# Sample-token value products in the attention pair loop: issue order of the per-batch matmuls and the steps that hold them

A Trainium2 kernel in raw Bass, reviewed for correctness before it was run.

## The reference

~~~python
import math
import jax, jax.numpy as jnp
from jax import lax
import numpy as np
D_MODEL = 1024
BATCH = 1
SEQ = 1024
DEPTH = 2
DEC_BATCH = 8
DEC_SEQ = 4
PAST_LEN = 4096
PAGE_SIZE = 128
N_EVEN = (DEPTH + 1) // 2
N_ODD = DEPTH // 2
CONV_CH_A = D_MODEL // 2
CONV_CH_B = D_MODEL // 2
IN_AB = 2 * CONV_CH_A + 3 * CONV_CH_B
KA = 31
KB = 3
KF = 3
HEAD_DIM = 64
N_HEADS = D_MODEL // HEAD_DIM
D_FF = ((8 * D_MODEL // 3 + 255) // 256) * 256
BRANCHES = ((128, 1), (512, 4), (2048, 16))
MAX_WINDOW = 2048
Q_BLOCK = 128
RMS_EPS = 1e-6
LN_EPS = 1e-5
kernel_name = "hybrid_conformerconv_shortconv_dilatedswa_convffn_step"
def rms_norm(x, g):
    xf = x.astype(jnp.float32)
    y = xf * lax.rsqrt(jnp.mean(xf * xf, axis=-1, keepdims=True) + RMS_EPS)
    return (y * g.astype(jnp.float32)).astype(x.dtype)
def causal_dwconv(x, state, w):
    k = w.shape[0]
    xp = jnp.concatenate([state.astype(x.dtype), x], axis=1)
    y = lax.conv_general_dilated(xp, w.astype(x.dtype)[:, None, :], (1,), 'VALID',
                                 dimension_numbers=('NWC', 'WIO', 'NWC'),
                                 feature_group_count=x.shape[-1])
    return y, xp[:, xp.shape[1] - (k - 1):]
def conv_mixers(h, st_a, st_b, w_in, wa, ba, lg, lb, wb, w_out):
    z = h @ w_in
    ca, cb = CONV_CH_A, CONV_CH_B
    glu = z[..., :ca] * jax.nn.sigmoid(z[..., ca:2 * ca])
    a, st_a_new = causal_dwconv(glu, st_a, wa)
    af = (a + ba.astype(a.dtype)).astype(jnp.float32)
    mu = jnp.mean(af, axis=-1, keepdims=True)
    var = jnp.mean(jnp.square(af - mu), axis=-1, keepdims=True)
    an = (af - mu) * lax.rsqrt(var + LN_EPS) * lg.astype(jnp.float32) + lb.astype(jnp.float32)
    a_out = (an * jax.nn.sigmoid(an)).astype(h.dtype)
    o = 2 * ca
    gate_b = z[..., o:o + cb]
    gate_c = z[..., o + cb:o + 2 * cb]
    x_t = z[..., o + 2 * cb:o + 3 * cb]
    cbo, st_b_new = causal_dwconv(gate_c * x_t, st_b, wb)
    b_out = gate_b * cbo
    y = jnp.concatenate([a_out, b_out], axis=-1) @ w_out
    return y, st_a_new, st_b_new
def conv_ffn(h, st, w_in, wc, w_down):
    z = h @ w_in
    g, st_new = causal_dwconv(z[..., :D_FF], st, wc)
    return (jax.nn.silu(g) * z[..., D_FF:]) @ w_down, st_new
def alibi_slopes():
    return jnp.asarray(2.0 ** (-8.0 * np.arange(1, N_HEADS + 1) / N_HEADS), dtype=jnp.float32)
def qkv_split(h, w_qkv):
    b, t, _ = h.shape
    z = (h @ w_qkv).reshape(b, t, 3, N_HEADS, HEAD_DIM)
    return z[:, :, 0], z[:, :, 1], z[:, :, 2]
def dilated_branch_prompt(q, k, v, steps, dil, slopes):
    bsz, s_len, nh, hd = q.shape
    sd = s_len // dil
    qb = math.gcd(sd, Q_BLOCK)
    nb = sd // qb
    qf = q.astype(jnp.float32).reshape(bsz, nb, qb, dil, nh, hd)
    pad = ((0, 0), (steps, 0), (0, 0), (0, 0), (0, 0))
    kp = jnp.pad(k.astype(jnp.float32).reshape(bsz, sd, dil, nh, hd), pad)
    vp = jnp.pad(v.astype(jnp.float32).reshape(bsz, sd, dil, nh, hd), pad)
    start = jnp.arange(nb) * qb
    idx = start[:, None] + jnp.arange(qb + steps)[None, :]
    kb = kp[:, idx]
    vb = vp[:, idx]
    s = jnp.einsum('bnirhc,bnjrhc->bnrhij', qf, kb) * (1.0 / math.sqrt(hd))
    ii = jnp.arange(qb)[:, None]
    jj = jnp.arange(qb + steps)[None, :]
    rel = ii + steps - jj
    valid = (rel >= 0) & (rel <= steps) & ((start[:, None, None] + jj - steps) >= 0)[:, :, :]
    bias = -slopes[:, None, None] * (dil * rel).astype(jnp.float32)[None]
    s = jnp.where(valid[None, :, None, None], s + bias, -jnp.inf)
    m = jnp.max(s, axis=-1, keepdims=True)
    p = jnp.exp(s - m)
    l = jnp.sum(p, axis=-1)
    o = jnp.einsum('bnrhij,bnjrhc->bnirhc', p, vb)
    lt = jnp.transpose(l, (0, 1, 4, 2, 3))
    o = (o / lt[..., None]).reshape(bsz, s_len, nh, hd)
    lse = (jnp.transpose(m[..., 0], (0, 1, 4, 2, 3)) + jnp.log(lt)).reshape(bsz, s_len, nh)
    return o, lse
def dilated_branch_sample(q, kc, vc, buf_len, steps, dil, slopes):
    t = q.shape[1]
    hd = q.shape[-1]
    msteps = jnp.arange(steps + 1)
    idx = buf_len + jnp.arange(t)[:, None] - dil * msteps[None, :]
    valid = idx >= 0
    idxc = jnp.maximum(idx, 0)
    kg = kc.astype(jnp.float32)[:, idxc]
    vg = vc.astype(jnp.float32)[:, idxc]
    s = jnp.einsum('bthc,btmhc->bhtm', q.astype(jnp.float32), kg) * (1.0 / math.sqrt(hd))
    s = s - slopes[:, None, None] * (dil * msteps).astype(jnp.float32)[None, None, :]
    s = jnp.where(valid[None, None], s, -jnp.inf)
    m = jnp.max(s, axis=-1, keepdims=True)
    p = jnp.exp(s - m)
    l = jnp.sum(p, axis=-1)
    lt = jnp.transpose(l, (0, 2, 1))
    o = jnp.einsum('bhtm,btmhc->bthc', p, vg) / lt[..., None]
    lse = jnp.transpose(m[..., 0], (0, 2, 1)) + jnp.log(lt)
    return o, lse
def merge_branches(outs, lses):
    w = jax.nn.softmax(jnp.stack(lses, axis=0), axis=0)
    return jnp.sum(w[..., None] * jnp.stack(outs, axis=0), axis=0)
def dilated_attention_prompt(q, k, v, slopes):
    outs, lses = [], []
    for window, dil in BRANCHES:
        o, l = dilated_branch_prompt(q, k, v, window // dil, dil, slopes)
        outs.append(o)
        lses.append(l)
    return merge_branches(outs, lses)
def dilated_attention_sample(q, kc, vc, buf_len, slopes):
    outs, lses = [], []
    for window, dil in BRANCHES:
        o, l = dilated_branch_sample(q, kc, vc, buf_len, window // dil, dil, slopes)
        outs.append(o)
        lses.append(l)
    return merge_branches(outs, lses)
def setup_inputs(seed: int = 0) -> dict:
    key = jax.random.key(seed)
    ks = jax.random.split(key, 24)
    win_len = min(MAX_WINDOW, PAST_LEN)
    f32 = jnp.float32
    nrm = lambda k, shape, scale: jax.random.normal(k, shape, f32) * scale
    return {
        "x_prompt": nrm(ks[0], (BATCH, SEQ, D_MODEL), 1.0),
        "x_sample": nrm(ks[1], (DEC_BATCH, DEC_SEQ, D_MODEL), 1.0),
        "state_conv_a": nrm(ks[2], (N_EVEN, DEC_BATCH, KA - 1, CONV_CH_A), 0.5),
        "state_conv_b": nrm(ks[3], (N_EVEN, DEC_BATCH, KB - 1, CONV_CH_B), 1.0),
        "cache_k": nrm(ks[4], (N_ODD, DEC_BATCH, win_len, N_HEADS, HEAD_DIM), 1.0),
        "cache_v": nrm(ks[5], (N_ODD, DEC_BATCH, win_len, N_HEADS, HEAD_DIM), 1.0),
        "state_ffn": nrm(ks[6], (DEPTH, DEC_BATCH, KF - 1, D_FF), 1.0),
        "g_mix": 1.0 + nrm(ks[7], (DEPTH, D_MODEL), 0.02),
        "g_ffn": 1.0 + nrm(ks[8], (DEPTH, D_MODEL), 0.02),
        "g_final": 1.0 + nrm(ks[9], (D_MODEL,), 0.02),
        "w_in_ab": nrm(ks[10], (N_EVEN, D_MODEL, IN_AB), D_MODEL ** -0.5),
        "conv_a_w": nrm(ks[11], (N_EVEN, KA, CONV_CH_A), KA ** -0.5),
        "conv_a_b": nrm(ks[12], (N_EVEN, CONV_CH_A), 0.02),
        "ln_a_g": 1.0 + nrm(ks[13], (N_EVEN, CONV_CH_A), 0.02),
        "ln_a_b": nrm(ks[14], (N_EVEN, CONV_CH_A), 0.02),
        "conv_b_w": nrm(ks[15], (N_EVEN, KB, CONV_CH_B), KB ** -0.5),
        "w_out_ab": nrm(ks[16], (N_EVEN, CONV_CH_A + CONV_CH_B, D_MODEL), (CONV_CH_A + CONV_CH_B) ** -0.5),
        "w_qkv": nrm(ks[17], (N_ODD, D_MODEL, 3 * N_HEADS * HEAD_DIM), D_MODEL ** -0.5),
        "w_o": nrm(ks[18], (N_ODD, N_HEADS * HEAD_DIM, D_MODEL), (N_HEADS * HEAD_DIM) ** -0.5),
        "w_ffn_in": nrm(ks[19], (DEPTH, D_MODEL, 2 * D_FF), D_MODEL ** -0.5),
        "conv_f_w": nrm(ks[20], (DEPTH, KF, D_FF), KF ** -0.5),
        "w_down": nrm(ks[21], (DEPTH, D_FF, D_MODEL), D_FF ** -0.5),
    }
def reference(x_prompt, x_sample, state_conv_a, state_conv_b, cache_k, cache_v, state_ffn,
              g_mix, g_ffn, g_final, w_in_ab, conv_a_w, conv_a_b, ln_a_g, ln_a_b, conv_b_w, w_out_ab,
              w_qkv, w_o, w_ffn_in, conv_f_w, w_down):
    slopes = alibi_slopes()
    bp, bs = x_prompt.shape[0], x_sample.shape[0]
    buf_len = cache_k.shape[2]
    hp, hs = x_prompt, x_sample
    pa, sa, pb, sb, pk, sk, pv, sv, pf, sf = [], [], [], [], [], [], [], [], [], []
    for layer in range(DEPTH):
        i = layer // 2
        xn_p = rms_norm(hp, g_mix[layer])
        xn_s = rms_norm(hs, g_mix[layer])
        if layer % 2 == 0:
            za = jnp.zeros((bp, KA - 1, CONV_CH_A), hp.dtype)
            zb = jnp.zeros((bp, KB - 1, CONV_CH_B), hp.dtype)
            yp, na, nb_ = conv_mixers(xn_p, za, zb, w_in_ab[i], conv_a_w[i], conv_a_b[i],
                                      ln_a_g[i], ln_a_b[i], conv_b_w[i], w_out_ab[i])
            ys, ma, mb = conv_mixers(xn_s, state_conv_a[i], state_conv_b[i], w_in_ab[i], conv_a_w[i],
                                     conv_a_b[i], ln_a_g[i], ln_a_b[i], conv_b_w[i], w_out_ab[i])
            pa.append(na)
            pb.append(nb_)
            sa.append(ma)
            sb.append(mb)
        else:
            q, k, v = qkv_split(xn_p, w_qkv[i])
            att = dilated_attention_prompt(q, k, v, slopes)
            yp = att.reshape(bp, hp.shape[1], N_HEADS * HEAD_DIM).astype(hp.dtype) @ w_o[i]
            keep = min(MAX_WINDOW, k.shape[1])
            pk.append(k[:, k.shape[1] - keep:])
            pv.append(v[:, v.shape[1] - keep:])
            qs, ks_, vs_ = qkv_split(xn_s, w_qkv[i])
            kc = jnp.concatenate([cache_k[i].astype(ks_.dtype), ks_], axis=1)
            vc = jnp.concatenate([cache_v[i].astype(vs_.dtype), vs_], axis=1)
            att_s = dilated_attention_sample(qs, kc, vc, buf_len, slopes)
            ys = att_s.reshape(bs, hs.shape[1], N_HEADS * HEAD_DIM).astype(hs.dtype) @ w_o[i]
            sk.append(kc[:, kc.shape[1] - buf_len:])
            sv.append(vc[:, vc.shape[1] - buf_len:])
        hp = hp + yp
        hs = hs + ys
        zf = jnp.zeros((bp, KF - 1, D_FF), hp.dtype)
        fp, nfp = conv_ffn(rms_norm(hp, g_ffn[layer]), zf, w_ffn_in[layer], conv_f_w[layer], w_down[layer])
        fs, nfs = conv_ffn(rms_norm(hs, g_ffn[layer]), state_ffn[layer], w_ffn_in[layer], conv_f_w[layer], w_down[layer])
        hp = hp + fp
        hs = hs + fs
        pf.append(nfp)
        sf.append(nfs)
    y_prompt = rms_norm(hp, g_final)
    y_sample = rms_norm(hs, g_final)
    p_conv_a = jnp.stack(pa)
    s_conv_a = jnp.stack(sa)
    p_conv_b = jnp.stack(pb)
    s_conv_b = jnp.stack(sb)
    p_k = jnp.stack(pk)
    s_k = jnp.stack(sk)
    p_v = jnp.stack(pv)
    s_v = jnp.stack(sv)
    p_ffn = jnp.stack(pf)
    s_ffn = jnp.stack(sf)
    return (y_prompt, y_sample, p_conv_a, s_conv_a, p_conv_b, s_conv_b, p_k, s_k, p_v, s_v, p_ffn, s_ffn)
_drawn_inputs = setup_inputs
def setup_inputs(seed=0):
    import zlib
    import numpy as np
    out = dict(_drawn_inputs(seed))
    spreads = {}
    factors = {'g_final': 23.479, 'conv_a_b': 3.507, 'ln_a_g': 17.732, 'ln_a_b': 43.495, 'g_ffn': 2.796}
    for name, (base, spread) in spreads.items():
        noise = np.random.default_rng([zlib.crc32(name.encode()), seed]).standard_normal(out[name].shape)
        drawn = base * np.exp(spread * noise) if base else spread * noise
        out[name] = __import__('jax').numpy.asarray(drawn.astype(out[name].dtype))
    for name, factor in factors.items():
        out[name] = (out[name] * factor).astype(out[name].dtype)
    return out
~~~

## The kernel before

This version passed the check below.

Parts that the change does not touch are left out, as marked.

~~~python
from contextlib import ExitStack
import numpy as np
import concourse.bass as bass
from concourse import mybir
F32 = mybir.dt.float32
F32R = mybir.dt.float32r
ALU = mybir.AluOpType
ACT = mybir.ActivationFunctionType
ds = bass.ds
P = 128
D = 1024
KD = D // P
NP_, NB, NQ = 1024, 8, 4
NS = NB * NQ
T = NP_ + NS
NT, TS = 3, T // 3
CA = 4
KA, KB, KF = 31, 3, 3
PAD = KA - 1
DFF = 2816
NJ = DFF // P
NG = NJ // 2
NH, HD = 16, 64
NPAIR = NH // 2
PAST = 2048
NKEY = 896
KT_TILES = NKEY // P
NKEYS = NKEY + NS
MASKED = -1.0e30
BRANCHES = ((128, 1), (512, 4), (2048, 16))
LN_EPS, RMS_EPS = 1e-5, 1e-6
KEPT = PAST - NQ
U_IN, U_OUT, U_FFN, U_QKV, U_WO = 0, 20, (28, 126), 94, 118
NUNITS = 192
MIX_ORDER = []
for _c in range(CA):
    MIX_ORDER += [("s", _c), ("a", _c)]
for _c in range(CA):
    MIX_ORDER += [("C", _c), ("X", _c), ("G", _c)]
def plan_uses():
    first, last, named, n = {}, {}, {}, 0
    def unit(u, k=1):
        nonlocal n
        first[u], last[u] = n, n + k - 1
        n += k
    def name(key, k=1):
        nonlocal n
        named[key] = n
        n += k
    unit(0)
    for u in range(1, 20):
        unit(u)
    name("ln_mean")
    name("ln_var")
    for u in range(20, 28):
        unit(u)
    for layer in range(2):
        if layer == 1:
            name("stats2")
            for p in range(NPAIR):
                for x in range(3):
                    unit(U_QKV + 3 * p + x)
                name(("vrows", p))
                name(("scores", p), 16)
            for m in range(KD):
                unit(U_WO + m)
        u = U_FFN[layer]
        unit(u)
        for x in range(1, 4):
            unit(u + x)
        u += 4
        for _g in range(1, NG):
            for x in range(4):
                unit(u + x)
            for x in range(2):
                unit(u + 4 + x, 4)
            u += 6
        for x in range(2):
            unit(u + x, 4)
    name("stats4")
    return first, last, named
FIRST, LAST, NAMED = plan_uses()
BLOCKS = ((0, 7), (0, 0), (1, 7), (1, 0), (0, 6), (0, 1), (1, 6), (1, 1),
          (0, 5), (0, 2), (1, 5), (1, 2), (0, 4), (1, 4), (0, 3), (1, 3))
SAMPLE_STEPS = {9: (0, 1, 2), 11: (3, 4, 5), 14: (6, 7)}
SQ0 = {0: 0, "ln": 8, 1: 12, 2: 20, 3: 28, 4: 36}
def at(base, i, step):
    return base if i is None else i * step + base
def build(nc, xT, wstream, par, ident_d, ones_d, stA, stB, stF, kv, wtab, sbias, cache_k, cache_v,
          h_spill, o_y, o_pA, o_sA, o_pB, o_sB, o_kT, o_vT, o_sk, o_sv, o_pF, o_sF):
    base0 = (nc.sbuf_base + 31) // 32 * 32
    with ExitStack() as ctx:
        def place(name, shape, dt, off):
            size = int(np.prod(shape[1:])) * 4
            return nc.alloc_sbuf_tensor_at(name, shape, dt, offset=off), off + (size + 31) // 32 * 32
        def sem(name):
            return ctx.enter_context(nc.semaphore(name))
        off = base0
        H0 = off
        h, off = place("h", [P, KD, T], F32, off)
        X0 = off
        xs, off = place("xs", [P, 2, KD, T], F32R, off)
        M0 = off
        hid, off = place("hid", [P, 2, 2, 2, T], F32R, off)
        w_raw, off = place("w_raw", [P, 3, 1024], F32, off)
        w_sp, off = place("w_sp", [P, 3, 2, 1024], F32R, off)
        T0 = off
        rst, off = place("rst", [P, T], F32, off)
        ident, off = place("ident", [P, P], F32, off)
        ones, off = place("ones", [P, P], F32, off)
        NPAR = par.shape[1]
        pt, off = place("pt", [P, NPAR], F32, off)
        eps, off = place("eps", [P, 4], F32, off)
        T1 = off
        BS, off = place("BS", [P, CA, NB, KB - 1 + NQ], F32, off)
        pa_st, off = place("pa_st", [P, CA, PAD], F32, off)
        pb_st, off = place("pb_st", [P, CA, KB - 1], F32, off)
        sx, off = place("sx", [P, NJ, NB, KF - 1 + NQ], F32, off)
        pf_st, off = place("pf_st", [P, NJ, KF - 1], F32, off)
        g3, off = place("g3", [P, PAD + T], F32, off)
        spare, off = place("spare", [P, T], F32, off)
        AS, off = place("AS", [P, CA, NB, PAD + NQ], F32, off)
        tmp, off = place("tmp", [P, T], F32, off)
        sil, off = place("sil", [P, PAD + T], F32, off)
        acc, off = place("acc", [P, T], F32, off)
        prod, off = place("prod", [P, 2, NB, KA], F32, off)
        assert off <= nc.sbuf_usable_end
        gbuf = g3
        g0, o2 = place("g0", [P, PAD + T], F32, M0)
        g1, o2 = place("g1", [P, PAD + T], F32, o2)
        g2, o2 = place("g2", [P, PAD + T], F32, o2)
        cb, o2 = place("cb", [P, CA, T], F32, o2)
        assert o2 <= M0 + 2 * 2 * 2 * T * 4
        G = [g0, g1, g2, g3]
        Y = [spare[:, :], g0[:, PAD:], g1[:, PAD:], g2[:, PAD:]]
        att, _ = place("att", [P, KD, T], F32, M0)
        neg_s, o2 = place("neg_s", [P, 3, 1024], F32, H0)
        kvr, o2 = place("kvr", [P, 4, NKEY], F32, o2)
        vrow, o2 = place("vrow", [P, 8, P], F32, o2)
        so, o2 = place("so", [P, 2, P], F32, o2)
        vnew, o2 = place("vnew", [NS, P], F32, o2)
        nmx, o2 = place("nmx", [P, 16], F32, o2)
        lsum, o2 = place("lsum", [P, 2, 16], F32, o2)
        snm, o2 = place("snm", [64, 8], F32, o2)
        assert o2 <= X0
        wt, o2 = place("wt", [P, 2, 1024], F32, T1)
        QT, o2 = place("QT", [P, T], F32, o2)
        KT, o2 = place("KT", [P, T], F32, o2)
        VT, o2 = place("VT", [P, T], F32, o2)
        pT, o2 = place("pT", [P, 8, P], F32, o2)
        spT, o2 = place("spT", [P, 8, 88], F32, o2)
        qb, o2 = place("qb", [P, 8 * 72], F32, o2)
        qa, o2 = place("qa", [P, 64], F32, o2)
        sps, o2 = place("sps", [64, NKEYS], F32, o2)
        assert o2 <= nc.sbuf_usable_end
        reg = [ctx.enter_context(nc.psum_tensor(f"reg{i}", [P, 3, 512], F32)) for i in range(2)]
        ob = ctx.enter_context(nc.psum_tensor("ob", [P, 2, 512], F32))
        def region(use):
            return reg[use % 2][:, :, 0:TS]
        def tok(ap):
            return ap.rearrange("p (s t) -> p s t", s=NT)
        cols, c0 = {}, 0
        for key, n in (("g", 5 * KD), ("wa", CA * KA), ("ba", CA), ("lg", CA), ("lb", CA), ("wb", CA * KB),
                       ("wf", 2 * NJ * KF)):
            cols[key] = c0
            c0 += n
        def pc(key, idx):
            return pt[:, cols[key] + idx:cols[key] + idx + 1]
        def pc_dyn(key, idx):
            return pt[:, ds(idx + cols[key], 1)] if not isinstance(idx, int) else pc(key, idx)
        par_in, ident_in, st_in, sx_in = (sem(s) for s in ("par_in", "ident_in", "st_in", "sx_in"))
        h_in = [sem(f"h_in{i}") for i in range(4)]
        w_in = [sem(f"w_in{i}") for i in range(3)]
        kv_in = [sem(f"kv_in{i}") for i in range(4)]
        wt_in = [sem(f"wt_in{i}") for i in range(2)]
        sb_in, h_back, kv_out = sem("sb_in"), sem("h_back"), sem("kv_out")
        copied, st_out, ff_out, y_out = sem("copied"), sem("st_out"), sem("ff_out"), sem("y_out")
        w_hi, w_lo = sem("w_hi"), sem("w_lo")
        full, free = sem("region_full"), sem("region_free")
        x_hi, x_lo = sem("x_hi"), sem("x_lo")
        sq_ok, sum_ok, st_full, std_ok = (sem(s) for s in ("sq_ok", "sum_ok", "st_full", "std_ok"))
        sig_ok, glu_ok, ysum_ok, ycen_ok, yn_ok = (sem(s) for s in ("sig_ok", "glu_ok", "ysum_ok", "ycen_ok", "yn_ok"))
        pads_ok = sem("pads_ok")
        sigr_ok, cr_ok, cb_ok, cbr_ok = (sem(s) for s in ("sigr_ok", "cr_ok", "cb_ok", "cbr_ok"))
        conv_ok, silu_ok, silr_ok, hist_ok = (sem(s) for s in ("conv_ok", "silu_ok", "silr_ok", "hist_ok"))
        hid_hi, hid_lo = sem("hid_hi"), sem("hid_lo")
        y_ok = sem("y_ok")
        q_ok, ss_full, ss_free = sem("q_ok"), sem("ss_full"), sem("ss_free")
        kv_used, exp_ok, p_ok, pt_full, pt_a, pt_b, pv_ok, o_free = (
            sem(s) for s in ("kv_used", "exp_ok", "p_ok", "pt_full", "pt_a", "pt_b", "pv_ok", "o_free"))
        sp_exp, sp_ok, spt_full, spt_ok = (sem(s) for s in ("sp_exp", "sp_ok", "spt_full", "spt_ok"))
        so_ok, so_full, so_free = (sem(s) for s in ("so_ok", "so_full", "so_free"))
        v_chain, a_chain, g_chain = sem("v_chain"), sem("a_chain"), sem("g_chain")
        class Chain:
            def __init__(self, eng, s):
                self.eng, self.s, self.n = eng, s, 0
            def __call__(self, ins):
                ins.then_inc(self.s, 1)
                self.n += 1
                self.eng.wait_ge(self.s, self.n)
            def restart(self):
                self.eng.sem_clear(self.s)
                self.n = 0
        def in_unit(L, g, x):
            return U_FFN[L] + (x if g == 0 else 6 * g - 2 + x)
# ... lines 206 to 236 left out
        def h_ready(eng, s, m):
# ... lines 238 to 243 left out
            else:
                L = 0 if s == 2 else 1
# ... lines 246 to 249 left out
        def _(sp):
# ... lines 251 to 312 left out
            def kv_item(p, x):
                src = kv[ds(p, 1), x].rearrange("a p c -> (a p) c")
                sp.dma_start(kvr[:, x % 4, :], src).then_inc(kv_in[x % 4], 16)
            r0 = FIRST[U_QKV]
            with sp.Fori(0, NPAIR) as p:
                sp.wait_ge(so_free, p + 1)
                for x in range(16):
# ... lines 320 to 326 left out
                    if x >= 4:
                        sp.wait_ge(kv_used, p * 16 + (x - 3))
                    kv_item(p, x)
                sp.wait_ge(free, p * 20 + (r0 + 4 + 15))
# ... lines 331 to 358 left out
            sp.wait_ge(y_out, 16 * KD)
        @block.tensor
        def _(pe):
            def open_use(r, i=None, step=24):
                if i is not None or r >= 2:
                    pe.wait_ge(free, at(r - 1, i, step))
            def in_proj(u, r, i=None, ustep=12, rstep=24, x_at=None, order=range(KD), part=range(KD), midway=None):
                pe.wait_ge(w_lo, at(u + 1, i, ustep))
                open_use(r, i, rstep)
                out = region(r)
                w = w_sp[:, u % 3]
                for n in part:
# ... lines 371 to 373 left out
                    if x_at is not None:
                        pe.wait_ge(x_lo, x_at + n + 1)
                    for wh, xh in ((0, 0), (0, 1), (1, 0)):
                        for t in range(NT):
                            mm = nc.tensor.matmul(out[:, t, :], w[:, wh, k * P:(k + 1) * P],
                                                  xs[:, xh, k, t * TS:(t + 1) * TS],
                                                  start=(n == 0 and wh + xh == 0), stop=(n == KD - 1 and wh == 1))
                if KD - 1 in part:
                    mm.then_inc(full, 1)
            def down_proj(u, r, par_g, i=None):
                pe.wait_ge(w_lo, at(u + 1, i, 12))
                w = w_sp[:, u % 3]
                for m in range(4):
                    open_use(r + m, i)
                    out = region(r + m)
                    for kk in range(2):
                        for wh, xh in ((0, 0), (0, 1), (1, 0)):
                            for t in range(NT):
                                mm = nc.tensor.matmul(out[:, t, :], w[:, wh, kk * 512 + m * P:kk * 512 + (m + 1) * P],
                                                      hid[:, par_g, kk, xh, t * TS:(t + 1) * TS],
                                                      start=(kk == 0 and wh + xh == 0), stop=(kk == 1 and wh == 1))
                    mm.then_inc(full, 1)
            def column_means(r, ready, src):
                pe.wait_ge(*ready)
                open_use(r)
                for t in range(NT):
                    mm = nc.tensor.matmul(region(r)[:, t, :], ones[:, :], src[:, t * TS:(t + 1) * TS],
                                          start=True, stop=True)
                mm.then_inc(full, 1)
            def first_units(s, n, u, x_at):
                in_proj(u, FIRST[u], x_at=x_at)
                pe.wait_ge(sum_ok, SQ0[s] + KD)
                for x in range(2):
                    mm = nc.tensor.matmul(ob[:, x, :], ones[:, :], acc[:, 512 * x:512 * x + 512], start=True, stop=True)
                mm.then_inc(st_full, 1)
                def sample_tokens():
                    pe.wait_ge(std_ok, n - 1)
                    nc.tensor.matmul(ob[:, 0, 0:NS], ones[:, :], acc[:, NP_:], start=True, stop=True).then_inc(st_full, 1)
                in_proj(u + 1, FIRST[u + 1], midway=sample_tokens)
            pe.wait_ge(ident_in, 32)
            first_units(0, 2, 0, 0)
            with pe.Fori(0, 3) as i:
                for x in range(6):
                    in_proj(2 + x, FIRST[2 + x], i, 6, 6)
            mix = (4, 5, 6, 7, 0, 1, 2, 3)
            column_means(NAMED["ln_mean"], (ysum_ok, 1), acc)
            in_proj(U_OUT, FIRST[U_OUT], x_at=KD, order=mix, part=range(4))
            column_means(NAMED["ln_var"], (sum_ok, SQ0["ln"] + CA), acc)
            in_proj(U_OUT + 1, FIRST[U_OUT + 1], order=mix, part=range(4))
            in_proj(U_OUT, FIRST[U_OUT], x_at=KD, order=mix, part=range(4, 8))
            in_proj(U_OUT + 1, FIRST[U_OUT + 1], order=mix, part=range(4, 8))
            for m in range(2, KD):
                in_proj(U_OUT + m, FIRST[U_OUT + m], order=mix)
            def ffn(L):
                s, e = (1, 2) if L == 0 else (3, 5)
                first_units(s, (5, 8)[L], in_unit(L, 0, 0), e * KD)
                for x in range(2, 4):
                    in_proj(in_unit(L, 0, x), FIRST[in_unit(L, 0, x)])
                def down(g, i):
                    pe.wait_ge(hid_lo, at(NJ * L + 2 * g + 2, i, 4))
                    for x in range(2):
                        u = down_unit(L, g, x)
                        down_proj(u, FIRST[u], g % 2, i)
                with pe.Fori(0, (NG - 1) // 2) as i:
                    for g in (1, 2):
                        for x in range(4):
                            u = in_unit(L, g, x)
                            in_proj(u, FIRST[u], i)
                        down(g - 1, i)
                down(NG - 1, None)
            ffn(0)
            column_means(NAMED["stats2"], (sum_ok, SQ0[2] + KD), acc)
            pe.wait_ge(x_lo, 4 * KD)
            r0 = FIRST[U_QKV]
            with pe.Fori(0, NPAIR) as p:
                def opened(r):
                    pe.wait_ge(free, p * 20 + (r - 1))
                for x in range(3):
                    in_proj(U_QKV + x, r0 + x, p, 3, 20)
                pe.wait_ge(q_ok, p + 1)
                pe.wait_ge(o_free, p * 2 + 1)
                def score_sample(b):
                    pe.wait_ge(kv_in[b % 4], p * 64 + 16 * (b // 4 + 1))
                    for bank, lo, hi_ in ((0, 0, 512), (1, 512, NKEY)):
                        mm = nc.tensor.matmul(ob[0:64, bank, 0:hi_ - lo], qb[:, 64 * b:64 * b + 64],
                                              kvr[:, b % 4, lo:hi_], start=(b == 0), stop=(b == NB - 1))
                    mm.then_inc(kv_used, 1)
                def scores(n):
                    hh, b = BLOCKS[n]
                    opened(r0 + 4 + n)
                    out = reg[(r0 + 4 + n) % 2]
                    for lo in range(0, P * (b + 1), 512):
                        w = min(512, P * (b + 1) - lo)
                        mm = nc.tensor.matmul(out[:, lo // 512, 0:w], QT[HD * hh:HD * hh + HD, b * P:(b + 1) * P],
                                              KT[HD * hh:HD * hh + HD, lo:lo + w], start=True, stop=True)
                    mm.then_inc(full, 1)
                for b in range(4):
                    score_sample(b)
                pe.wait_ge(free, p * 20 + (r0 + 3))
                vr = reg[(r0 + 3) % 2]
                for t in range(8):
                    nc.tensor.transpose(vr[:, t // 4, (t % 4) * P:(t % 4 + 1) * P], VT[:, t * P:(t + 1) * P], ident[:, :])
                nc.tensor.transpose(vr[0:NS, 2, 0:P], VT[:, NP_:T], ident[:, :]).then_inc(full, 1)
                score_sample(4)
                score_sample(5)
                scores(0)
                scores(1)
                score_sample(6)
                score_sample(7)
                nc.tensor.matmul(ob[0:64, 1, NKEY - 512:NKEYS - 512], qa[:, :], KT[:, NP_:T],
                                 start=True, stop=True).then_inc(ss_full, 1)
                scores(2)
                def turn(n):
                    b = BLOCKS[n][1]
                    pe.wait_ge(p_ok, p * 16 + (n + 1))
                    for kb in range(b + 1):
                        mm = nc.tensor.transpose(reg[kb // 4][:, 2, (kb % 4) * P:(kb % 4 + 1) * P],
                                                 neg_s[:, n % 3, kb * P:(kb + 1) * P], ident[:, :])
                    mm.then_inc(pt_full, 1)
                def weigh(n):
                    hh, b = BLOCKS[n]
                    pe.wait_ge(pt_a, p * 16 + (n + 1))
                    if b >= 4:
                        pe.wait_ge(pt_b, p * 8 + (sum(x[1] >= 4 for x in BLOCKS[:n]) + 1))
                    if n == 0:
                        pe.wait_ge(ss_free, p + 1)
                    if n == 1:
                        pe.wait_ge(spt_ok, p * 2 + 2)
                    rows = slice(HD * hh, HD * hh + HD)
                    for kb in range(b + 1):
                        mm = nc.tensor.matmul(ob[rows, b // 4, (b % 4) * P:(b % 4 + 1) * P],
                                              vrow[:, kb, rows], pT[:, kb, :],
                                              start=(kb == 0), stop=(kb == b))
                    mm.then_inc(pv_ok, 1)
                def turn_sample():
                    pe.wait_ge(sp_ok, p + 1)
                    for t in range(KT_TILES):
                        nc.tensor.matmul(ob[:, 0, 64 * t:64 * t + 64], sps[:, t * P:(t + 1) * P], ident[0:64, 0:64],
                                         start=True, stop=True)
                    nc.tensor.matmul(ob[0:NS, 0, 448:512], sps[:, NKEY:NKEYS], ident[0:64, 0:64],
                                     start=True, stop=True).then_inc(spt_full, 1)
                def weigh_sample(b):
                    pe.wait_ge(kv_in[b % 4], p * 64 + 16 * (2 + b // 4 + 1))
                    out = reg[1][32 * (b % 4):32 * (b % 4) + 32, 2, 256 + P * (b // 4):256 + P * (b // 4) + P]
                    for t in range(KT_TILES):
                        nc.tensor.matmul(out, spT[:, t, 8 * b:8 * b + 32], kvr[:, b % 4, t * P:(t + 1) * P],
                                         start=(t == 0), stop=False)
                    nc.tensor.matmul(out, spT[0:NS, 7, 8 * b:8 * b + 32], vnew[:, :],
                                     start=False, stop=True).then_inc(kv_used, 1)
                for n in range(16):
                    turn(n)
                    if n + 3 < 16:
                        scores(n + 3)
                    for b in SAMPLE_STEPS.get(n, ()):
                        weigh_sample(b)
                    if n == 15:
                        pe.wait_ge(so_ok, p + 1)
                        for x in range(2):
                            mm = nc.tensor.transpose(reg[1][:, 2, 256 + P * x:256 + P * x + P], so[:, x, :], ident[:, :])
                        mm.then_inc(so_full, 1)
                    weigh(n)
                    if n == 0:
                        turn_sample()
                pe.wait_ge(so_free, p + 2)
            for m in range(KD):
                in_proj(U_WO + m, FIRST[U_WO + m], x_at=4 * KD if m == 0 else None)
            ffn(1)
            column_means(NAMED["stats4"], (sum_ok, SQ0[4] + KD), acc)
        @block.scalar
        def _(act):
            chain = Chain(act, a_chain)
            def square(s, m, src):
                k = SQ0[s] + m
                if k >= 2:
                    act.wait_ge(sum_ok, k - 1)
                nc.scalar.activation(sqb[k % 2], src, ACT.Square).then_inc(sq_ok, 1)
            def gain_hi(s, e, m):
                nc.scalar.activation(xs[:, 0, m, :], h[:, m, :], ACT.Copy, scale=pc("g", s * KD + m)).then_inc(x_hi, 1)
            def std(r, dst, scale, e):
                act.wait_ge(full, r + 1)
                nc.scalar.activation(tok(dst), region(r), ACT.Sqrt, bias=eps[:, e:e + 1], scale=scale).then_inc(std_ok, 1)
            def std_parts(n):
                act.wait_ge(st_full, n - 1)
                nc.scalar.activation(rst[:, 0:NP_].rearrange("p (x t) -> p x t", x=2), ob[:, :, :], ACT.Sqrt,
                                     bias=eps[:, 0:1]).then_inc(std_ok, 1)
                act.wait_ge(st_full, n)
                nc.scalar.activation(rst[:, NP_:], ob[:, 0, 0:NS], ACT.Sqrt, bias=eps[:, 0:1]).then_inc(std_ok, 1)
            act.wait_ge(par_in, 16)
            act.wait_ge(pads_ok, 1)
            split_hi(act, 0)
            for m in range(KD):
                h_ready(act, 0, m)
                gain_hi(0, 0, m)
                square(0, m, h[:, m, :])
                if m in (1, 3):
                    split_hi(act, (m + 1) // 2)
            hi_after(act, 0)
            std_parts(2)
            for c in range(CA):
                if c > 0:
                    hi_after(act, 2 * c)
                act.wait_ge(free, FIRST[2 * c] + 1)
                if c > 0:
                    act.wait_ge(glu_ok, c)
                nc.scalar.activation(sil[:, PAD:], tmp[:, :], ACT.Sigmoid).then_inc(sig_ok, 1)
                hi_after(act, 2 * c + 1)
            for u in range(8, 20):
                hi_after(act, u)
            act.wait_ge(full, LAST[19] + 1)
            for c in range(CA):
                act.wait_ge(free, FIRST[10 + 3 * c] + 1)
                nc.scalar.activation(xs[:, 0, CA + c, :], cb[:, c, :], ACT.Copy).then_inc(x_hi, 1)
            for c in range(CA):
                if c < CA - 1:
                    act.wait_ge(ycen_ok, c + 1)
                else:
                    act.wait_ge(free, NAMED["ln_mean"] + 1)
                square("ln", c, Y[c])
            std(NAMED["ln_var"], tmp[:, :], 2.0, 1)
            for c in range(CA):
                act.wait_ge(yn_ok, c + 1)
                chain(nc.scalar.activation(Y[c], Y[c], ACT.Silu, scale=pc("lg", c), bias=pc("lb", c)))
                nc.scalar.activation(xs[:, 0, c, :], Y[c], ACT.Copy).then_inc(x_hi, 1)
            for m in range(KD):
                hi_after(act, U_OUT + m)
                h_ready(act, 1, m)
                square(1, m, h[:, m, :])
            def ffn(L):
                s, e = (1, 2) if L == 0 else (3, 5)
                act.wait_ge(full, LAST[(U_OUT, U_WO)[L] + KD - 1] + 1)
                for m in range(KD):
                    h_ready(act, s, m)
                    gain_hi(s, e, m)
                hi_after(act, in_unit(L, 0, 0))
                std_parts((4, 6)[L])
                def chunk(g, c, i, skip=False):
                    A = At(i)
                    j = NJ * L + 2 * g + c
                    ug, uu = in_unit(L, g, 2 * c), in_unit(L, g, 2 * c + 1)
                    if not skip:
                        hi_after(act, ug, i)
                    act.wait_ge(conv_ok, A.chunk(j + 1))
                    nc.scalar.activation(sil[:, PAD:], acc[:, :], ACT.Silu).then_inc(silu_ok, 1)
                    hi_after(act, uu, i)
                    act.wait_ge(free, A.use(FIRST[uu] + 1))
                    nc.scalar.activation(hid[:, g % 2, c, 0, :], tmp[:, :], ACT.Copy).then_inc(hid_hi, 1)
                chunk(0, 0, None, skip=True)
                chunk(0, 1, None)
                with act.Fori(0, (NG - 1) // 2) as i:
                    for g in (1, 2):
                        for c in range(2):
                            chunk(g, c, i)
                        for x in range(2):
                            hi_after(act, down_unit(L, g - 1, x), i)
                s2 = 2 if L == 0 else 4
                for m in range(KD):
                    h_ready(act, s2, m)
                    if m == 0:
                        act.wait_ge(hid_lo, NJ * (L + 1))
                    square(s2, m, h[:, m, :])
                    if L == 0:
                        gain_hi(2, 3, m)
                    if m % 4 == 3:
                        hi_after(act, down_unit(L, NG - 1, m // 4))
            ffn(0)
            std(NAMED["stats2"], rst[:, :], 1.0, 0)
            r0 = FIRST[U_QKV]
            with act.Fori(0, NPAIR) as p:
                def probs(n):
                    b = BLOCKS[n][1]
                    act.wait_ge(free, p * 20 + (r0 + 5 + n))
                    nc.scalar.activation(neg_s[:, n % 3, 0:P * (b + 1)], neg_s[:, n % 3, 0:P * (b + 1)], ACT.Exp,
                                         bias=nmx[:, n:n + 1], scale=-1.0,
                                         accum_out=lsum[:, 0, n:n + 1]).then_inc(exp_ok, 1)
                def outputs(half):
# ... lines 649 to 656 left out
                for n in range(16):
                    b = BLOCKS[n][1]
                    if b >= 4:
                        act.wait_ge(pt_full, p * 16 + (n + 1))
                        nc.scalar.activation(pT[:, 4:b + 1, :], reg[1][:, 2, 0:P * (b - 3)].rearrange("p (k q) -> p k q", q=P),
                                             ACT.Copy).then_inc(pt_b, 1)
                    if n + 2 < 16:
                        probs(n + 2)
                    if n == 0:
                        act.wait_ge(spt_full, p + 1)
                        nc.scalar.activation(spT[:, 0:7, 0:64], ob[:, 0, 0:448].rearrange("p (t r) -> p t r", r=64),
                                             ACT.Copy).then_inc(spt_ok, 1)
                        nc.scalar.activation(spT[0:NS, 7, 0:64], ob[0:NS, 0, 448:512], ACT.Copy).then_inc(spt_ok, 1)
                    if n in (3, 5, 7):
                        x = (n - 3) // 2
                        split_hi(act, U_QKV + 3 + x, p, 3, p * 20 + (r0 + x + 1))
                    if n == 14:
                        act.wait_ge(kv_used, p * 16 + 16)
                        nc.scalar.activation(so[:, :, :], reg[1][:, 2, 256:512].rearrange("p (x c) -> p x c", c=P),
                                             ACT.Copy).then_inc(so_ok, 1)
                        outputs(1)
# ... lines 678 to 689 left out
        def _(pool):
# ... lines 691 to 725 left out
            def ffn(L):
                def chunk(g, c, i):
                    A = At(i)
# ... lines 729 to 769 left out
        def _(dve):
# ... lines 771 to 868 left out
            PER = 7
# ... lines 870 to 896 left out
            def ffn(L):
# ... lines 898 to 901 left out
                def hidden_lo(g, c, i):
                    A = At(i)
# ... lines 904 to 906 left out
                def chunk(g, c, i):
                    A = At(i)
# ... lines 909 to 978 left out
            dve.wait_ge(so_free, 1)
            nc.vector.memset(spT[:, :, :], 0.0).then_inc(o_free, 1)
            dve.wait_ge(o_free, 1)
            dve.wait_ge(kv_out, 16)
# ... lines 983 to 985 left out
            with dve.Fori(0, NPAIR) as p:
# ... lines 987 to 995 left out
                for hh in range(2):
                    rows = slice(HD * hh, HD * hh + HD)
                    src = QT[rows, NP_:].rearrange("p (b q) -> p b q", b=NB)
                    qb_v = qb[rows, :].rearrange("p (b s) -> p b s", s=72)[:, :, NQ * hh:NQ * hh + NQ]
                    qa_v = qa[rows, :].rearrange("p (b s) -> p b s", s=8)[:, :, NQ * hh:NQ * hh + NQ]
                    chain(nc.vector.tensor_copy(qb_v, src))
                    ins = nc.vector.tensor_copy(qa_v, src)
# ... lines 1003 to 1011 left out
                opened(r0 + 3, p, 20)
                vr = reg[(r0 + 3) % 2]
                chain(nc.vector.tensor_copy(vrow[:, :, :], vr[:, 0:2, :].rearrange("p a (t c) -> p (a t) c", c=P)))
                nc.vector.tensor_copy(vnew[:, :], vr[0:NS, 2, 0:P]).then_inc(free, 1)
                def neg_scores(n):
                    hh, b = BLOCKS[n]
# ... lines 1018 to 1023 left out
                    nc.vector.tensor_tensor_reduce(out=neg_s[:, n % 3, 0:w],
                                                   in0=reg[r % 2][:, 0:2, :].rearrange("p a c -> p (a c)")[:, 0:w],
                                                   in1=wt[:, hh, 1024 - w:1024], scale=-1.0, scalar=3.0e38,
                                                   op0=ALU.add, op1=ALU.min, accum_out=nmx[:, n:n + 1]).then_inc(free, 1)
# ... lines 1028 to 1042 left out
                for n in range(16):
                    b = BLOCKS[n][1]
                    wait(pt_full, 16, n + 1)
                    k = min(b + 1, 4)
                    nc.vector.tensor_copy(pT[:, 0:k, :], reg[0][:, 2, 0:P * k].rearrange("p (k q) -> p k q", q=P)).then_inc(pt_a, 1)
                    if n + 2 < 16:
                        neg_scores(n + 2)
# ... lines 1050 to 1055 left out
                    if n == 15:
                        wait(so_full, 1, 1)
                        for hh in range(2):
                            rows = slice(HD * hh, HD * hh + HD)
                            dst = att[rows, ds(p, 1), NP_:].rearrange("p a (b q) -> p (a b) q", b=NB)
                            src = reg[1][rows, 2, 256:512].rearrange("p (b r) -> p b r", b=NB)[:, :, NQ * hh:NQ * hh + NQ]
                            ins = nc.vector.tensor_copy(dst, src)
                            if hh == 0:
# ... lines 1064 to 1084 left out
def bias_tables():
# ... lines 1086 to 1092 left out
    for hd in range(NH):
        for j in range(NQ):
# ... lines 1095 to 1097 left out
            for b in range(NB):
                s[b, NKEY + NQ * b:NKEY + NQ * (b + 1)] = branch_bias(j - np.arange(NQ), slopes[hd])
    return prompt, sample.reshape(NPAIR + 1, 2 * NS, NKEYS)
def key_positions():
    far = (16 * np.arange((PAST - 512) // 16)[:, None] + np.arange(NQ)[None, :]).ravel()
    return np.concatenate([far, np.arange(PAST - 512, PAST)])
def kernel(**inputs):
# ... lines 1105 to 1107 left out
    def chunks(x):
        n = x.shape[-1] // P
        y = x.reshape(x.shape[:-1] + (n, P))
        return np.ascontiguousarray(np.moveaxis(np.moveaxis(y, -1, 0), -1, 1))
    xT = np.concatenate([chunks(a["x_prompt"][0]), chunks(a["x_sample"].reshape(NS, D))], axis=2)
    def col_unit(w, col):
        return w[:, col:col + P].reshape(KD, P, P).transpose(1, 0, 2).reshape(P, 1024)
# ... lines 1115 to 1162 left out
    }
    nc = bacc.Bacc("TRN2", target_bir_lowering=False, num_devices=1)
    arrays = {f"in_{k}": np.ascontiguousarray(v) for k, v in arrays.items()}
    ins = [nc.dram_tensor(k, v.shape, F32, kind="ExternalInput").ap() for k, v in arrays.items()]
    spill = nc.dram_tensor("h_spill", (P, KD, T), F32, kind="Internal").ap()
    res = [nc.dram_tensor(f"out_{k}", s, F32, kind="ExternalOutput").ap() for k, s in outs.items()]
    build(nc, *ins, spill, *res)
    r = run_bass_kernel_spmd(nc, [arrays], core_ids=[0]).results[0]
    o = {k: np.asarray(r[f"out_{k}"]) for k in outs}
    def rows(x):
        y = np.moveaxis(np.moveaxis(x, 1, -1), 0, -1)
        return y.reshape(y.shape[:-2] + (-1,))
    y = rows(o["y"])
    kT, vT = (o[k].transpose(2, 0, 1).reshape(T, D) for k in ("kT", "vT"))
    def cache(kept, new):
        return np.concatenate([kept.reshape(NB, KEPT, NH, HD), new.reshape(NB, NQ, NH, HD)], axis=1)[None]
    return (y[:NP_][None], y[NP_:].reshape(NB, NQ, D),
            rows(o["pA"])[None, None], rows(o["sA"])[None],
            rows(o["pB"])[None, None], rows(o["sB"])[None],
            kT[:NP_].reshape(1, 1, NP_, NH, HD), cache(o["sk"], kT[NP_:]),
            vT[:NP_].reshape(1, 1, NP_, NH, HD), cache(o["sv"], vT[NP_:]),
            np.stack([rows(x)[None] for x in o["pF"]]), np.stack([rows(x) for x in o["sF"]]))
~~~

## The change

The eight per-batch products of sample probabilities and cached values are issued as two groups of four instead of one batch after another. Within a group the matmuls alternate over the four 32-column tiles of the PE array, so neighbouring matmuls write different PSUM quadrants and can overlap. `SAMPLE_STEPS` now holds one group of four at step 10 and one at step 14, matching the four `kvr` slots. The arithmetic and the output layout are meant to stay the same.

~~~diff
--- before.py
+++ after.py
@@ -81,9 +81,9 @@
     return first, last, named
 FIRST, LAST, NAMED = plan_uses()
 BLOCKS = ((0, 7), (0, 0), (1, 7), (1, 0), (0, 6), (0, 1), (1, 6), (1, 1),
           (0, 5), (0, 2), (1, 5), (1, 2), (0, 4), (1, 4), (0, 3), (1, 3))
-SAMPLE_STEPS = {9: (0, 1, 2), 11: (3, 4, 5), 14: (6, 7)}
+SAMPLE_STEPS = {10: (0, 1, 2, 3), 14: (4, 5, 6, 7)}
 SQ0 = {0: 0, "ln": 8, 1: 12, 2: 20, 3: 28, 4: 36}
 def at(base, i, step):
     return base if i is None else i * step + base
 def build(nc, xT, wstream, par, ident_d, ones_d, stA, stB, stF, kv, wtab, sbias, cache_k, cache_v,
@@ -511,22 +511,26 @@
                         nc.tensor.matmul(ob[:, 0, 64 * t:64 * t + 64], sps[:, t * P:(t + 1) * P], ident[0:64, 0:64],
                                          start=True, stop=True)
                     nc.tensor.matmul(ob[0:NS, 0, 448:512], sps[:, NKEY:NKEYS], ident[0:64, 0:64],
                                      start=True, stop=True).then_inc(spt_full, 1)
-                def weigh_sample(b):
-                    pe.wait_ge(kv_in[b % 4], p * 64 + 16 * (2 + b // 4 + 1))
-                    out = reg[1][32 * (b % 4):32 * (b % 4) + 32, 2, 256 + P * (b // 4):256 + P * (b // 4) + P]
+                def weigh_samples(batches):
+                    for b in batches:
+                        pe.wait_ge(kv_in[b % 4], p * 64 + 16 * (2 + b // 4 + 1))
+                    rows = [slice(32 * (b % 4), 32 * (b % 4) + 32) for b in batches]
+                    c0 = 256 + P * (batches[0] // 4)
                     for t in range(KT_TILES):
-                        nc.tensor.matmul(out, spT[:, t, 8 * b:8 * b + 32], kvr[:, b % 4, t * P:(t + 1) * P],
-                                         start=(t == 0), stop=False)
-                    nc.tensor.matmul(out, spT[0:NS, 7, 8 * b:8 * b + 32], vnew[:, :],
-                                     start=False, stop=True).then_inc(kv_used, 1)
+                        for b, r in zip(batches, rows):
+                            nc.tensor.matmul(reg[1][r, 2, c0:c0 + P], spT[:, t, 8 * b:8 * b + 32],
+                                             kvr[:, b % 4, t * P:(t + 1) * P], start=(t == 0), stop=False)
+                    for b, r in zip(batches, rows):
+                        nc.tensor.matmul(reg[1][r, 2, c0:c0 + P], spT[0:NS, 7, 8 * b:8 * b + 32], vnew[:, :],
+                                         start=False, stop=True).then_inc(kv_used, 1)
                 for n in range(16):
                     turn(n)
                     if n + 3 < 16:
                         scores(n + 3)
-                    for b in SAMPLE_STEPS.get(n, ()):
-                        weigh_sample(b)
+                    if n in SAMPLE_STEPS:
+                        weigh_samples(SAMPLE_STEPS[n])
                     if n == 15:
                         pe.wait_ge(so_ok, p + 1)
                         for x in range(2):
                             mm = nc.tensor.transpose(reg[1][:, 2, 256 + P * x:256 + P * x + P], so[:, x, :], ident[:, :])
~~~

## The check

The check is the build for the chip, then a run in the instruction-level simulator with its race detector on. The run must end, and the outputs must be finite and agree with the reference within bounds. The ways it can end:

A. it passes
B. a data race: two accesses to the same memory (SBUF, PSUM or DRAM) that nothing orders, a PSUM bank conflict among them
C. a semaphore race: a wait that different increments can meet, or an increment or clear that is not ordered with a wait and can change what the wait sees
D. deadlock or hang: instructions wait on each other for ever, whether the build finds the cycle, the simulator stops, or the run times out
E. NaN or inf turns up in an output or on the way
F. wrong values: finite, but they differ from the reference by more than the check allows
G. a read of memory that was never written or still holds another tile's data, or an access out of bounds
H. the build refuses the kernel: no space, an operand or instruction that the hardware rules do not allow, or a check of the builder such as low-precision accumulation
I. the chip stops the program with an error

## The review, before the run

**Least trusted place: `reg[1]` bank 2 at step 10.** The bank has two tenants. `turn(n)` writes transposes for `kb >= 4` to `reg[kb // 4][:, 2, (kb % 4) * P:...]`, and the sample products use columns 256:512.

For every step with `b >= 4`, ScalarE reads that bank. It waits on `pt_full` at `p * 16 + (n + 1)`, copies `reg[1][:, 2, 0:P * (b - 3)]` to `pT`, and increments `pt_b`.

From `BLOCKS`, b at steps 8 to 15 is 5, 2, 5, 2, 4, 4, 3, 3. The old steps 9, 11 and 14 all have b < 4. At those steps ScalarE has no transpose copy from the bank, and the preceding `weigh` has already waited for the last `pt_b`.

The new step 10 has `BLOCKS[10] = (1, 5)`. The PE's order there is:
- `turn(10)` writes columns 0:256 of the bank and raises `pt_full`.
- `scores(13)` waits only on `free`, which VectorE's `neg_scores(11)` satisfies one step earlier. It writes banks 0 and 1.
- `weigh_samples((0,1,2,3))` waits only on `kv_in`, then writes columns 256:384 in all four quadrants.
- `weigh(10)` waits on `pt_b`, but only after those writes.

ScalarE's read of `reg[1][:, 2, 0:256]` for step 10 becomes ready at `pt_full`. Nothing makes the sample matmuls wait for it. `kv_in` comes from DMAs gated on `kv_used` 5 to 8, which the key scores raised long before.

The columns are disjoint, but bank and quadrants are the same. The Trainium skill's page "PSUM — Partial Sum Buffer" says that a TensorE write and a ScalarE read of one bank and quadrant at once is a collision, even on disjoint columns, and that guarding must be by bank. `scores(13)` may delay the PE, but that is timing and not an order.

**Step 14.** `BLOCKS[14]` has b = 3, so `turn(14)` stays in `reg[0]`. `weigh(13)` waited on the last `pt_b`. ScalarE's copy to `so` waits on `kv_used` at `p * 16 + 16`, which is 8 key and 8 value increments. Safe.

**Interleaved accumulation groups.** Each output is 32 partitions starting at `32 * (b % 4)`, so the four open groups lie in four separate quadrants. The written-bits cleared by `start=(t == 0)` are per bank and quadrant, so no group clears another. Batches b and b + 4 share a quadrant, but run at steps 10 and 14. Later transposes at steps 12 and 13 write columns 0:128 after the first four groups have closed. Safe.

**Layout.** `c0` is 256 for the first group and 384 for the second, as before. `spT[:, t, 8 * b:8 * b + 32]` ends at 88 for b = 7, which is its width. Safe.

**`kvr` slots.** A value wait is `p * 64 + 48` or `p * 64 + 64`, matching the third and fourth load of each slot. The four batches of a group use four different slots. `kv_used` still rises in batch order, after every `kvr` read of the group. Safe.

**Deadlock.** Values 0 to 3 need `kv_used` up to 8 within the pair, which the key scores reach. Values 4 to 7 need 9 to 12, all raised at step 10 and wanted at step 14. No cycle appears in the code shown; the SP lines left out carry a small residual risk.

**`spT` and `vnew`.** `weigh(1)` waits on `spt_ok` at `p * 2 + 2`, well before step 10. `vnew` is written before the `free` increment that later score uses pass. Safe.

**Numerics.** The order of additions within each batch is unchanged.

The remaining doubt is whether the detector judges PSUM by bank or by byte.

A 0.11, B 0.80, C 0.01, D 0.02, E 0.01, F 0.02, G 0.01, H 0.01, I 0.01

Forecast: B

## The result

The version failed with a data race.

~~~text
PsumBankConflict: PSUM bank conflict (core 0): Activation READ(reg1) and the earlier PE WRITE(reg1) both use PSUM bank 5, partitions 0-31, and nothing orders them: the earlier instruction is PE instruction #7156 and engine Activation is only synchronized with PE instructions through #7149. Two engines may not access one 2048-byte PSUM bank within the same 32-partition quadrant at the same time, reads included and whether or not their bytes overlap (here partitions 0-31 on PE and 0-127 on Activation): the bank is one single-ported RAM per partition and the hardware does not arbitrate. On trn2 the NEFF runs to completion and NRT reports TRAINIUM_NC_ERROR_TYPE_PSUM_COLLISION (NRT_EXEC_COMPLETED_WITH_ERR, code 1004), a colliding read can return corrupted data and a colliding Activation or DVE write is mostly dropped; measured for every pairing of a PE write, an Activation read or write and a DVE read or write in one block, clean across quadrants and across banks. Order the two with a semaphore wait, or put them on different banks. (neuron-cc's scheduler fences such pairs, in a pass concourse does not run; Tile serializes the accesses to each PSUM bank.)
Prior Instruction I-3843 :  PE Matmult out=[dt.float32@reg1_set+1280:[[1536, 32], [1, 128]]] in=[dt.float32@kvr_77_set+128:[[3584, 128], [1, 128]], dt.float32@spT_89_set+88:[[704, 128], [1, 32]]] start_tensor_calc=False stop_tensor_calc=False tile_size=(128, 32) tile_position=(0, 0) 
Current Instruction I-6560 : ACT Activation wait:S[pt_full]>=R[Activation_tmp_6557] out=[dt.float32@pT_88_set+512:[[1024, 128], [1, 256]]] in=[dt.float32@reg1_set+1024:[[1536, 128], [1, 256]], 0, 1, 0] func=ActivationFunctionType.Copy  update:S[pt_b]++1
~~~

## The repair

A later version passed the same check. Against the failing version:

~~~diff
--- before.py
+++ after.py
@@ -76,19 +76,19 @@
                 unit(u + 4 + x, 4)
             u += 6
         for x in range(2):
             unit(u + x, 4)
     name("stats4")
     return first, last, named
 FIRST, LAST, NAMED = plan_uses()
 BLOCKS = ((0, 7), (0, 0), (1, 7), (1, 0), (0, 6), (0, 1), (1, 6), (1, 1),
           (0, 5), (0, 2), (1, 5), (1, 2), (0, 4), (1, 4), (0, 3), (1, 3))
-SAMPLE_STEPS = {10: (0, 1, 2, 3), 14: (4, 5, 6, 7)}
+SAMPLE_STEPS = {9: (0, 1, 2, 3), 14: (4, 5, 6, 7)}
 SQ0 = {0: 0, "ln": 8, 1: 12, 2: 20, 3: 28, 4: 36}
 def at(base, i, step):
     return base if i is None else i * step + base
 def build(nc, xT, wstream, par, ident_d, ones_d, stA, stB, stF, kv, wtab, sbias, cache_k, cache_v,
           h_spill, o_y, o_pA, o_sA, o_pB, o_sB, o_kT, o_vT, o_sk, o_sv, o_pF, o_sF):
     base0 = (nc.sbuf_base + 31) // 32 * 32
     with ExitStack() as ctx:
         def place(name, shape, dt, off):
             size = int(np.prod(shape[1:])) * 4
~~~

## Why

**The fault.** The change moves the first group of sample products to step 10 with `SAMPLE_STEPS = {10: (0, 1, 2, 3), 14: (4, 5, 6, 7)}`. The products go to `reg[1][r, 2, c0:c0 + P]`, which is bank 2 of `reg[1]`. That bank also receives the transposes with `kb >= 4` from `turn`, at `reg[kb // 4][:, 2, ...]`. ScalarE copies those out with `nc.scalar.activation(pT[:, 4:b + 1, :], reg[1][:, 2, 0:P * (b - 3)]...)` at every step with `b >= 4`.

The steps with `b >= 4` are 0, 2, 4, 6, 8, 10, 12 and 13. `SAMPLE_STEPS` previously used 9, 11 and 14, where no such copy takes place. `BLOCKS[10]` is `(1, 5)`, so step 10 has one.

**The order at step 10.**
- On the PE, `turn(10)` issues six transposes and the last raises `pt_full`.
- `scores(13)` issues two matmuls for its 640 columns, after a wait on `free`.
- `weigh_samples` waits only on `kv_in` and then writes bank 2.
- The wait on `pt_b` stands in `weigh(10)`, behind these writes.
- ScalarE's copy waits on `pt_full`, so it is ordered after the transposes. It is not ordered against the sample matmuls that follow them.

**The message.** The write at `reg1_set+1280` is 2 * 512 + 256, so it falls in bank 2 at column 256, over 128 columns and 32 partitions. The operand `spT_89_set+88` is `spT[:, 1, 0:32]` and `kvr_77_set+128` is slot 0 from column 128. Together they give batch 0 with t = 1.

The read at `reg1_set+1024` takes columns 0:256 and writes `pT_88_set+512`, which is `pT[:, 4:6, :]`, so b = 5. Steps 8 and 10 have b = 5. The copy of step 8 is already behind `weigh(8)`'s wait on `pt_b`, so this is the copy of step 10 in the same trip.

The two accesses share no byte. They share the bank and partitions 0-31, which is what the tool objects to.

ScalarE is synchronized with the PE through #7149. Counting two matmuls of `scores(13)`, four at t = 0 and one at t = 1 gives seven, which reaches #7156 if #7149 is the last transpose and waits are not numbered. The numbering rule is not shown.

**The repair.** Its only changed line is `SAMPLE_STEPS = {9: (0, 1, 2, 3), 14: (4, 5, 6, 7)}`. At step 9 b is 2, so `turn(9)` stays in `reg[0]` and ScalarE has no copy from bank 2.

The copy of step 8 is over, because `weigh(8)` waited for the fifth `pt_b` of the trip before the PE reached step 9. The copy of step 10 waits for a `pt_full` raised by `turn(10)`, which follows the step 9 products in PE order. Both sides are therefore ordered by existing semaphores, and the repair cures the fault rather than hiding it.

The interleaved loop in `weigh_samples` is unchanged in the version that passed, so interleaving the four column tiles is not the fault. The group at step 14 is unchanged too.

An alternative is to keep step 10 and place step 10's `pt_b` wait before `weigh_samples`. That is not run, and it could stall the PE there.

**Not settled.** The message names the t = 1 matmul of batch 0, while the t = 0 matmul before it is just as unordered. Why this pair was reported is not shown. Which loop trip it belongs to is not shown either.

## On a chip

It can, where the two accesses overlap in time. The Trainium skill's page on the Partial Sum Buffer says that a TensorE write and a ScalarE read of one bank and quadrant raise a collision error even at disjoint columns, that the run ends with status 1004, and that the read mostly returns wrong data. No chip run of this kernel is shown, and how often the two would overlap is not measured.

## The review in hindsight

The review was right, and it named the bank and the two engines that the tool then reported, and the step to which the reported operands point. The deciding step was to list b for steps 8 to 15 and compare the old and new `SAMPLE_STEPS` with it. That showed "The old steps 9, 11 and 14 all have b < 4", while step 10 has b = 5.

It then followed the PE's program order and found that "`weigh(10)` waits on `pt_b`, but only after those writes". It also noted that `scores(13)` could delay the PE without ordering anything, so it did not take likely timing for a guarantee.

Its stated doubt, whether the detector judges by bank or by byte, was answered by the message, which says "whether or not their bytes overlap". There is no real flaw in the argument.

## What to carry to other kernels

When work is moved to another step of an unrolled schedule, list for that step, and for neighbouring steps whose work may still be in flight, every engine that touches the same PSUM bank and quadrant, disjoint columns included. A semaphore raised by the earlier tenant's write does not order the reader against later writes by the same engine, and it does not hold those writes back. Look for the wait that tells the writer the reader is done, and check that it stands before the new writes in the writer's own program order. A step number in a table can carry an ordering rule that no line states.
